# A change to a kernel

A Trainium2 kernel in Tile. Each change is traced through the code before it is run; then its result is given, and at the end why.

## The inputs

From the reference program:

~~~python
D_MODEL = 1024
BATCH = 1
SEQ = 512
DEPTH = 1
DEC_BATCH = 1
DEC_SEQ = 64
PAST_LEN = 512
CHUNK = 64
N_HEADS = 16
KV_HEADS = 4
HEAD_DIM = 64
GROUP = N_HEADS // KV_HEADS
WINDOW = 128
N_WIN_CHUNKS = WINDOW // CHUNK
BAND = WINDOW + CHUNK
CONV_W = 31
D_CONV = D_MODEL
D_FF = ((8 * D_MODEL // 3 + 255) // 256) * 256
NUM_BUCKETS = 32
MAX_DISTANCE = 128
EPS = 1e-6
NEG = -1e30
Q_W = N_HEADS * HEAD_DIM
KV_W = KV_HEADS * HEAD_DIM
IN_W = Q_W + 2 * KV_W + 2 * D_CONV + 2 * D_MODEL
kernel_name = "chunk_causal_hybrid_swa_conformer_step"
_drawn_inputs = setup_inputs
def setup_inputs(seed: int = 0) -> dict:
    key = jax.random.key(seed)
    ks = jax.random.split(key, 32)
    f32 = jnp.float32
    nrm = lambda k, s, sc: jax.random.normal(k, s, f32) * sc
    return {
        "x_prompt": nrm(ks[0], (BATCH, SEQ, D_MODEL), 1.0),
        "x_sample": nrm(ks[1], (DEC_BATCH, DEC_SEQ, D_MODEL), 1.0),
        "cache_k": nrm(ks[2], (DEPTH, DEC_BATCH, WINDOW, KV_HEADS, HEAD_DIM), 1.0),
        "cache_v": nrm(ks[3], (DEPTH, DEC_BATCH, WINDOW, KV_HEADS, HEAD_DIM), 1.0),
        "cache_conv": nrm(ks[4], (DEPTH, DEC_BATCH, CONV_W - 1, D_CONV), 0.5),
        "c_prompt": nrm(ks[5], (BATCH, D_MODEL), 1.0),
        "c_sample": nrm(ks[6], (DEC_BATCH, D_MODEL), 1.0),
        "rel_table": nrm(ks[7], (NUM_BUCKETS, N_HEADS), 0.5),
        "w_ada": nrm(ks[8], (DEPTH, D_MODEL, 6 * D_MODEL), 0.5 * D_MODEL ** -0.5),
        "b_ada": nrm(ks[9], (DEPTH, 6 * D_MODEL), 0.01),
        "norm1_g": 1.0 + nrm(ks[10], (DEPTH, D_MODEL), 0.02),
        "norm2_g": 1.0 + nrm(ks[11], (DEPTH, D_MODEL), 0.02),
        "w_in": nrm(ks[12], (DEPTH, D_MODEL, IN_W), D_MODEL ** -0.5),
        "sink": nrm(ks[13], (DEPTH, N_HEADS), 0.5),
        "w_attn_out": nrm(ks[14], (DEPTH, Q_W, D_MODEL), Q_W ** -0.5),
        "dw_w": nrm(ks[15], (DEPTH, CONV_W, D_CONV), CONV_W ** -0.5),
        "dw_b": nrm(ks[16], (DEPTH, D_CONV), 0.01),
        "conv_ln_g": 1.0 + nrm(ks[17], (DEPTH, D_CONV), 0.02),
        "conv_ln_b": nrm(ks[18], (DEPTH, D_CONV), 0.01),
        "w_conv_out": nrm(ks[19], (DEPTH, D_CONV, D_MODEL), D_CONV ** -0.5),
        "w_out": nrm(ks[20], (DEPTH, D_MODEL, D_MODEL), D_MODEL ** -0.5),
        "w_ffn_up": nrm(ks[21], (DEPTH, D_MODEL, 2 * D_FF), D_MODEL ** -0.5),
        "w_ffn_down": nrm(ks[22], (DEPTH, D_FF, D_MODEL), D_FF ** -0.5),
        "final_g": 1.0 + nrm(ks[23], (D_MODEL,), 0.02),
    }
def setup_inputs(seed=0):
    import zlib
    import numpy as np
    out = dict(_drawn_inputs(seed))
    spreads = {}
    factors = {'rel_table': 5.102,
     'b_ada': 3.868,
     'norm1_g': 2.773,
     'norm2_g': 8.0,
     'sink': 64.0,
     'dw_b': 8.0,
     'conv_ln_g': 23.231,
     'conv_ln_b': 46.683,
     'final_g': 8.078}
    for name, (base, spread) in spreads.items():
        noise = np.random.default_rng([zlib.crc32(name.encode()), seed]).standard_normal(out[name].shape)
        drawn = base * np.exp(spread * noise) if base else spread * noise
        out[name] = __import__('jax').numpy.asarray(drawn.astype(out[name].dtype))
    for name, factor in factors.items():
        out[name] = (out[name] * factor).astype(out[name].dtype)
    return out
~~~

## The kernel

This version passes the check below. Parts that the changes do not touch are left out, as marked.

~~~python
import math
from contextlib import ExitStack, contextmanager
import numpy as np
import concourse.bass as bass
import concourse.tile as tile
from concourse import mybir
from concourse._compat import with_exitstack
from concourse.masks import make_identity
F32 = mybir.dt.float32
BF16 = mybir.dt.bfloat16
F32R = mybir.dt.float32r
AF = mybir.ActivationFunctionType
ALU = mybir.AluOpType
PSUM = bass.MemoryType.PSUM
DRAM = bass.MemoryType.DRAM
P = 128
D = 1024
KT = D // P
NS = 64
NP = 512
NT = NS + NP
CA = 320
CB = NT - CA
HALF = ((0, CA), (CA, NT))
SEG = (((0, NS, 1), (NS, CA, 0)), ((CA, NT, 0),))
NCH = NT // 64
DFF = 2816
FT = DFF // P
CW = 31
HIST = CW - 1
ZW = HIST + NS + HIST + NP
YW = NT + HIST
EPS = 1e-6
WINDOW = 128
BAND = WINDOW + 64
NB_KEYS = WINDOW + NT
NBLK = NB_KEYS // 64
V_N1, V_N2, V_NF, V_LG, V_LB, V_DB, V_BA, V_DW, V_SK, V_CT = 0, 8, 16, 24, 32, 40, 48, 96, 344, 352
V_W = 368
SH1, SC1, GT1, SH2, SC2, GT2 = 0, 8, 16, 24, 32, 40
N_EARLY = 4
SIDE = 5
LOADS = (0, -1, 1, 2, 3, -2, 4, 5, 6, 7)
ROW_SH = (0,)
COL_SH = tuple(k for k in range(KT) if k not in ROW_SH)
ENG = mybir.EngineType
TAPS = [2, 1, 1]
N_GLU = [("g", i) if s == 0 else ("a", i) for i in range(8) for s in range(2)]
N_P0 = [("v", 0), ("k", 0)] + [("q", i) for i in range(4)]
N_P1 = [("v", 1), ("k", 1)] + [("q", 4 + i) for i in range(4)]
N_GA = [("ga", i) for i in range(8)]
N_GB = [("gb", i) for i in range(8)]
N_IN = N_GLU + N_P0 + N_P1 + N_GB[:N_EARLY] + N_GA + N_GB[N_EARLY:]
@with_exitstack
def layer_kernel(ctx: ExitStack, tc: tile.TileContext, a):
    nc = tc.nc
    cp = ctx.enter_context(tc.tile_pool(name="cp", bufs=1))
    ps = ctx.enter_context(tc.tile_pool(name="ps", bufs=1, space=PSUM))
    dr = ctx.enter_context(tc.tile_pool(name="dr", bufs=1, space=DRAM))
    def sb(shape, tag, dt=F32, bufs=1):
        return cp.tile(shape, dt, tag=tag, name=tag, bufs=bufs)
    def bank(tag):
        return ps.tile([P, 512], F32, tag=tag, name=tag)
    def bank2(tag):
        return ps.tile([P, 2, 512], F32, tag=tag, name=tag)
# ... lines 66 to 70 left out
    for g in range(2):
        t = sb([P, D], f"kv{2 + g}")
        (nc.vector if g else nc.gpsimd).memset(t, 0.0)
        nc.sync.dma_start(out=t[0:1], in_=a["crow"][:, D * g : D * g + D])
        crow.append(t)
    ident = sb([P, P], "ident")
    make_identity(nc, ident)
# ... lines 78 to 86 left out
    nc.vector.memset(epsc, EPS)
    def rstd_rows(out, sqs, n, mk, whole=True):
        c = {CA: 80, CB: 128}[n]
        m = n // c
        st = out[:c, 504 : 504 + m]
        rs = sb([P, 4], "rs", bufs=2)[:c, :m]
        dgs = []
        def zero():
            nc.tensor.matmul(st, lhsT=one1[:, :c], rhs=zc[0:1].to_broadcast([1, m]), start=True, stop=False)
        def add(sq, last):
            for j in range(m):
                nc.tensor.matmul(
                    st[:, j : j + 1], lhsT=sq[:, j * c : j * c + c], rhs=ones[:, 0:1], start=False, stop=last and j == m - 1
                )
        def root():
            nc.scalar.activation(out=rs, in_=st, func=AF.Sqrt, bias=epsc[:c])
            nc.vector.reciprocal(out=rs, in_=rs)
            dg = mk()[:c, :n].rearrange("p (j x) -> p j x", x=c)
            dgs.append(dg)
            for j in range(m):
                if j % 2:
                    nc.scalar.activation(out=dg[:, j], in_=ident[:c, :c], func=AF.Copy, scale=rs[:, j : j + 1])
                else:
                    nc.vector.tensor_scalar(out=dg[:, j], in0=ident[:c, :c], scalar1=rs[:, j : j + 1], scalar2=None, op0=ALU.mult)
        def spread():
            for j in range(m):
                nc.tensor.matmul(out[:, j * c : j * c + c], lhsT=one[:c], rhs=dgs[0][:, j], start=True, stop=True)
            return out[:, :n]
# ... lines 115 to 117 left out
        for i, sq in enumerate(sqs):
# ... lines 119 to 121 left out
    def shift_split(x, o, hi, lo, f, h):
        for s0, s1, g in SEG[h]:
            xs = x[:, s0 - o : s1 - o]
            nc.scalar.activation(out=hi[:, s0:s1], in_=xs, func=AF.Identity, bias=ada[:, f, g : g + 1])
            nc.vector.scalar_tensor_tensor(
                out=lo[:, s0:s1], in0=xs, scalar=ada[:, f, g : g + 1], in1=hi[:, s0:s1].bitcast(F32),
                op0=ALU.add, op1=ALU.subtract,
            )
    def vcol(o, i):
        return vec[:, o + i : o + i + 1]
# ... lines 132 to 141 left out
    DCH = ((0, 8), (8, 16), (16, 22))
# ... lines 143 to 146 left out
    for i, (key, _, nk) in enumerate(chunks):
# ... lines 148 to 153 left out
    RAW, SPL = 3, 4
    hold = {}
    def load_raw():
        i = state["raw"]
        key, src, nk = chunks[i]
        t = sb([P, KT, P], "wraw", bufs=RAW)
        nc.sync.dma_start(out=t[:, :nk], in_=src)
        raws[i] = t
        state["raw"] = i + 1
    def split_unit():
        i, key, k0, n = units[state["unit"]]
# ... lines 165 to 173 left out
        nc.scalar.copy(out=hi, in_=src)
        nc.gpsimd.tensor_sub(out=lo, in0=src, in1=hi.bitcast(F32))
        split[key, k0] = (hi, lo)
        state["unit"] += 1
    def weights(key, ahead=2):
        while state["unit"] <= min(len(units) - 1, last_unit[key] + ahead):
            split_unit()
        while state["raw"] < min(len(chunks), units[last_unit[key]][0] + 1 + RAW):
            load_raw()
        def w(k, whole=False):
            hi, lo = split[key, k // 4 * 4]
            return hi.rearrange("p k n -> p (k n)") if whole else (hi[:, k % 4], lo[:, k % 4])
        return w
    def mm3(out, w, k, xh, xl, first, last):
        hi, lo = w(k)
        nc.tensor.matmul(out, lhsT=hi, rhs=xh, start=first, stop=False)
        nc.tensor.matmul(out, lhsT=hi, rhs=xl, start=False, stop=False)
        nc.tensor.matmul(out, lhsT=lo, rhs=xh, start=False, stop=last)
    mmtags = {"l": ["m0", "m1"], "i": 0}
    def mmbank():
        l = mmtags["l"]
        mmtags["i"] += 1
        return bank(l[mmtags["i"] % len(l)])
    def gemm(key, xs, halves=(0, 1)):
        out = []
        for h in halves:
            w = weights(key, 1 + h)
            b = mmbank()
            n = HALF[h][1] - HALF[h][0]
            for k in range(KT):
                xh, xl = xs(k, h)
                mm3(b[:, :n], w, k, xh, xl, k == 0, k == KT - 1)
            out.append(b[:, :n])
        return out
    with tc.tile_pool(name="sp", bufs=1) as sp:
        def st(shape, tag, dt=F32, bufs=1):
            return sp.tile(shape, dt, tag=tag, name=tag, bufs=bufs)
# ... lines 211 to 224 left out
        def load_first(k0):
            for i in range(SIDE):
                nc.sync.dma_start(out=raws[i][:, k0 : k0 + 4], in_=a["w_in"][i][:, k0 : k0 + 4])
        def in_pair(tags):
            return tuple(sb([P, 4, P], t, F32R) for t in tags)
        def in_kv(j):
            t = sb([P, 2, 4, P], f"kv{j}", F32R)
            return t[:, 0], t[:, 1]
# ... lines 233 to 251 left out
        FULL = ((0, NS, 1), (NS, NT, 0))
        cdram = dr.tile([2, D], F32, tag="cdram", name="cdram")
# ... lines 254 to 260 left out
        ssum = sb([P, NT], "gbr0")
        rstd = sb([P, NT], "gbr2")
        def ada_cols(out, wt, cbt, dumps, gs=(0, 1)):
            for g in gs:
                nc.vector.scalar_tensor_tensor(
                    out=dumps[g], in0=wt, scalar=1.0, in1=cbt[:, g], op0=ALU.mult, op1=ALU.mult,
                    accum_out=out[:, g : g + 1],
                )
        def scales(which, src, bias, norm, k0, k1):
            for k in range(k0, k1):
                nc.vector.scalar_tensor_tensor(
                    out=sc_a[:, which, k], in0=src[:, k], scalar=bias[:, k : k + 1],
                    in1=vcol(norm, k).to_broadcast([P, 2]), op0=ALU.add, op1=ALU.mult,
                )
        def ada_col(k, i0, i1):
            if k in ROW_SH:
                return
            for i in range(i0, i1):
                nc.tensor.matmul(
                    cols[:, 2 * k : 2 * k + 2], lhsT=wat[k][1][:, i], rhs=ct[:, i], start=i == 0, stop=i == KT - 1
                )
        def make_t(k):
            for s0, s1, g in FULL:
                nc.vector.scalar_tensor_tensor(
                    out=xt[k][:, s0:s1], in0=xt[k][:, s0:s1], scalar=sc_a[:, 0, k, g : g + 1],
                    in1=rstd[:, s0:s1], op0=ALU.mult, op1=ALU.mult,
                )
        def shift(k):
            f = SH1 + k
            src = cols[:, 2 * k : 2 * k + 2]
            if k in ROW_SH:
                src = ada[:, f]
                ada_cols(src, wat[k][1], cb, dumps)
            nc.vector.tensor_scalar_add(out=ada[:, f], in0=src, scalar1=vcol(V_BA, f))
        def make_h(k):
            f = SH1 + k
            make_t(k)
            for s0, s1, g in FULL:
                nc.scalar.activation(
                    out=hh[k][:, s0:s1], in_=xt[k][:, s0:s1], func=AF.Identity, bias=ada[:, f, g : g + 1]
                )
            for s0, s1, g in FULL:
                nc.vector.scalar_tensor_tensor(
                    out=hl[k][:, s0:s1], in0=xt[k][:, s0:s1], scalar=ada[:, f, g : g + 1],
                    in1=hh[k][:, s0:s1].bitcast(F32), op0=ALU.add, op1=ALU.subtract,
                )
# ... lines 307 to 319 left out
        with tc.manual_schedule(engines={ENG.PE, ENG.DVE, ENG.Activation, ENG.Pool}):
            nc.scalar.activation(out=ct, in_=vec[:, V_CT : V_CT + 16].rearrange("p (k g) -> p k g", g=2), func=AF.Silu)
            nc.vector.tensor_scalar_add(out=bsc, in0=vec[:, V_BA + SC1 : V_BA + SC1 + 8], scalar1=1.0)
            def broadcast(g):
                t = bank2("cva" if g else "sa")
                for j in range(2):
                    nc.tensor.matmul(
                        t[:, j], lhsT=one, rhs=crow[g][:, 512 * j : 512 * j + 512], start=True, stop=True
                    )
                nc.scalar.activation(out=cb[:, g], in_=t.rearrange("p a b -> p (a b)"), func=AF.Silu)
# ... lines 330 to 350 left out
            def keep_up(n):
                for _ in range(n):
                    nc.tensor.matmul(idle, lhsT=zr.to_broadcast([P, P]), rhs=zr.to_broadcast([P, 512]), start=True, stop=True)
            keep_up(6)
            parts_ = [rstd_rows(outs[h], None, c1 - c0, lambda h=h: sb([P, CA], f"gbr{1 - h}" if h else "lsum"), False) for h, (c0, c1) in enumerate(HALF)]
# ... lines 356 to 363 left out
            for h, (c0, c1) in enumerate(HALF):
                nc.scalar.copy(out=rstd[:, c0:c1], in_=parts_[h][2]())
                split_unit()
                if h == 0:
# ... lines 368 to 374 left out
            keep_up(6)
            cva = bank2("cva")
            acc_a = [bank("m0"), bank("m1"), bank("s2"), cva[:, 0], cva[:, 1]]
            acc_b = [tails[:, j // 2, CB * (j % 2) : CB * (j % 2) + CB] for j in range(4)]
            accs = [[acc_a[t][:, :CA], acc_b[t] if t < len(acc_b) else None] for t in range(SIDE)]
            for k in range(KT):
                n = k + 1
                if n < KT:
# ... lines 383 to 385 left out
                    make_h(n)
                between = [(lambda i=i: ada_col(k + 2, i, i + 1)) for i in range(KT)] if k + 2 < KT else []
                for i in range(3):
                    kpass(k, i)
                for _ in range({1: 3, 2: 2}.get(k, 0)):
                    split_unit()
        nc.sync.dma_start(out=cdram.rearrange("g d -> (g d)").unsqueeze(0), in_=cb[0:1].rearrange("p g d -> p (g d)"))
    def hx(k, h):
        c0, c1 = HALF[h]
        return hh[k][:, c0:c1], hl[k][:, c0:c1]
    zt = [sb([P, ZW], f"z{i}") for i in range(8)]
    cc = sb([P, 8, HIST], "gbr1")
    nc.sync.dma_start(out=cc, in_=a["ccT"])
    for i in range(8):
        nc.gpsimd.tensor_copy(out=zt[i][:, 0:HIST], in_=cc[:, i])
        nc.gpsimd.memset(zt[i][:, HIST + NS : 2 * HIST + NS], 0.0)
    ncv = sb([P, 8, 2, HIST], "ncv")
    mid = ctx.enter_context(ExitStack())
    ap_ = mid.enter_context(tc.tile_pool(name="ap", bufs=1))
    def at(shape, tag, dt=F32, bufs=1):
        return ap_.tile(shape, dt, tag=tag, name=tag, bufs=bufs)
    Z_P = 2 * HIST + NS
    sgs = {}
    def evac_g(h, b):
        c0, c1 = HALF[h]
        if h == 0:
            sgs[0] = at([P, NT], "sv")
        nc.scalar.activation(out=sgs[0][:, c0:c1], in_=b, func=AF.Sigmoid)
    def evac_a(i, h, b):
        z, s = zt[i], sgs[0]
        if h == 0:
            nc.vector.tensor_mul(out=z[:, HIST : HIST + NS], in0=b[:, :NS], in1=s[:, :NS])
            nc.vector.tensor_mul(out=z[:, Z_P : Z_P + CA - NS], in0=b[:, NS:CA], in1=s[:, NS:CA])
            nc.gpsimd.tensor_copy(out=ncv[:, i, 1], in_=z[:, NS : NS + HIST])
        else:
            nc.vector.tensor_mul(out=z[:, Z_P + CA - NS : ZW], in0=b, in1=s[:, CA:NT])
            nc.gpsimd.tensor_copy(out=ncv[:, i, 0], in_=z[:, ZW - HIST : ZW])
            if i:
                pending.append(i)
    pending, active = [], []
    cvtags = {"l": ["cva", "sa"]}
    def run_bg(n):
        for _ in range(n):
            while pending and len(active) < len(cvtags["l"]):
                used = [c[2] for c in active]
                tag = [t for t in cvtags["l"] if t not in used]
                if not tag:
                    break
                active.append([pending.pop(0), 0, tag[0]])
            if not active:
                return
            c = active.pop(0)
            conv_tap(*c)
            c[1] += 1
            if c[1] < CW:
                active.append(c)
    cvt = {}
    done = []
    def conv_done(i, acc):
        nc.scalar.copy(out=zt[i][:, 0:NS], in_=acc[:, 0:NS])
        nc.scalar.copy(out=zt[i][:, NS:NT], in_=acc[:, NS + HIST : YW])
        done.append(i)
        if len(done) == 2:
            ln["sum"] = sb([P, NT], "lsum")
            nc.gpsimd.tensor_add(out=ln["sum"], in0=zt[done[0]][:, :NT], in1=zt[i][:, :NT])
        elif len(done) > 2:
            nc.gpsimd.tensor_add(out=ln["sum"], in0=ln["sum"], in1=zt[i][:, :NT])
    ln = {}
    def conv_tap(i, j, tag):
        if j == 0:
            cvt[i] = bank2(tag)
        acc = cvt[i].rearrange("p a b -> p (a b)")[:, :YW]
        src = zt[i][:, j : j + YW]
        w = vcol(V_DW, i * CW + j)
        if j == 0:
            nc.vector.tensor_scalar(out=acc, in0=src, scalar1=w, scalar2=vcol(V_DB, i), op0=ALU.mult, op1=ALU.add)
        else:
            nc.vector.scalar_tensor_tensor(out=acc, in0=src, scalar=w, in1=acc, op0=ALU.mult, op1=ALU.add)
        if j == CW - 1:
            conv_done(i, acc)
    pbg = []
    def run_pbg(n):
        for _ in range(min(n, len(pbg))):
            pbg.pop(0)()
    def pool_tap(i, j):
        src = zt[i][:, j : j + YW]
        w = vcol(V_DW, i * CW + j)
        if j == 0:
            cvt[i] = sb([P, YW], "gbr0")
            nc.scalar.activation(out=cvt[i], in_=src, func=AF.Identity, scale=w, bias=vcol(V_DB, i))
            return
        t = at([P, YW], ("ph", "pl")[j % 2])
        nc.scalar.activation(out=t, in_=src, func=AF.Copy, scale=w)
        nc.gpsimd.tensor_add(out=cvt[i], in0=cvt[i], in1=t)
        if j == CW - 1:
            conv_done(i, cvt[i])
# ... lines 482 to 485 left out
    rb = bank("s2")
    nc.tensor.matmul(rb[0:16, 0:256], lhsT=tab, rhs=oneh, start=True, stop=True)
    rbs = at([16, 255], "bias1", bufs=2)
    nc.scalar.mul(rbs, rb[0:16, 0:255], -1.0)
    rbd = dr.tile([16, 64 * 255], F32, tag="rbd", name="rbd")
    nc.sync.dma_start(
        out=rbd.rearrange("h (q r) -> h q r", r=255),
        in_=rbs.unsqueeze(1).to_broadcast([16, 64, 255]),
    )
    pbg.extend([(lambda t=t: pool_tap(0, t)) for t in range(CW)])
    for t in range(SIDE):
        for h in range(2):
            if accs[t][h] is None:
                continue
            if t % 2:
                evac_a(t // 2, h, accs[t][h])
            else:
                evac_g(h, accs[t][h])
    def proj(kind, i, halves=(0, 1)):
        for h in halves:
            b = gemm(("in", N_IN.index((kind, i))), hx, (h,))[0]
            if kind == "g":
                evac_g(h, b)
            elif kind == "a":
                evac_a(i, h, b)
            elif kind == "k":
                evac_k(i, h, b)
            elif kind == "v":
                evac_v(i, h, b)
            elif kind == "q":
                evac_q(i, h, b)
            else:
                j = i // 2 if kind == "ga" else gbs(i)
                if h == 0 and i % 2 == 0 and (kind == "ga" or i >= N_EARLY):
                    sigs[j] = sb([P, 2, NT], f"kv{j}")
                c0, c1 = HALF[h]
                o = sigs[j][:, i % 2, c0:c1] if j in sigs else None
                if kind == "gb" and i < N_EARLY:
                    if h == 0:
                        gbr[i] = sb([P, YW], f"gbr{i}") if i < 3 else at([P, NT], "sv")
                    nc.scalar.copy(out=gbr[i][:, c0:c1], in_=b)
                elif kind == "ga":
                    nc.scalar.copy(out=o, in_=b)
                else:
                    nc.scalar.activation(out=o, in_=b, func=AF.Sigmoid)
    sigs, gbr = {}, {}
    def gbs(i):
        return 4 + (i // 2 + 2) % 4
    mmtags["l"] = ["m0", "m1", "s2", "s3"]
    proj(*N_GLU[SIDE - 1], (1,))
    for t in N_GLU[SIDE:]:
        proj(*t)
        run_bg(7)
        run_pbg(3)
    ko = sb([P, 2, 192], "ko")
    vo = sb([P, 2, 192], "vo")
    ckv = sb([P, 2, 2, P], "ckv")
    nc.sync.dma_start(out=ckv, in_=a["ckv"])
    nc.sync.dma_start(out=a["o_cache"], in_=a["ckv_tail"])
    qh = [sb([P, NCH, 4, 64], f"qa{p}", F32R) for p in range(2)]
    ql = [sb([P, NCH, 4, 64], f"qa{2 + p}", F32R) for p in range(2)]
    kh, kl, vh, vl = ([None, None] for _ in range(4))
    nsink = at([P, 8], "nsink")
    nc.vector.tensor_scalar_mul(nsink, vec[:, V_SK : V_SK + 8], -1.0)
    def load_bias(p):
        out = []
        for u in range(2):
            t = at([P, 2, BAND], f"bias{u}", bufs=2)
            for i in range(2):
                for s in range(2):
                    hd = (2 * p + s) * 4 + 2 * u + i
                    src = rbd[hd, 63 : 63 + 254 * 64].rearrange("(q r) -> q r", r=254)[:, :BAND]
                    nc.sync.dma_start(out=t[64 * i : 64 * i + 64, s], in_=src)
            out.append(t)
        return out
    def kv_store(p):
        kh[p] = sb([P, 2, NB_KEYS], f"kv{4 * p}", F32R)
        kl[p] = sb([P, 2, NB_KEYS], f"kv{4 * p + 1}", F32R)
        vh[p] = sb([P, NBLK, P], f"kv{4 * p + 2}", F32R)
        vl[p] = sb([P, NBLK, P], f"kv{4 * p + 3}", F32R)
        for t in (kh[p], kl[p]):
            nc.gpsimd.memset(t[0:64, 1].bitcast(F32), 0.0)
            nc.gpsimd.memset(t[64:128, 0].bitcast(F32), 0.0)
        for t in (vh[p], vl[p]):
            nc.gpsimd.memset(t[0:64, :, 64:128].bitcast(F32), 0.0)
            nc.gpsimd.memset(t[64:128, :, 0:64].bitcast(F32), 0.0)
        put_k(p, ckv[:, 0, p], 0)
        put_v(p, ckv[:, 1, p].rearrange("p (j d) -> p j d", d=64), 0, 2, compact=True)
    def put_k(p, src, c0):
        n = src.shape[-1]
        for s in range(2):
            r = slice(64 * s, 64 * s + 64)
            dst = kh[p][r, s, c0 : c0 + n]
            nc.scalar.copy(out=dst, in_=src[r])
            nc.vector.tensor_sub(out=kl[p][r, s, c0 : c0 + n], in0=src[r], in1=dst.bitcast(F32))
    def put_v(p, src, b0, n, compact=False):
        for s in range(2):
            r = slice(64 * s, 64 * s + 64)
            x = src[r] if compact else src[r, :, 64 * s : 64 * s + 64]
            dst = vh[p][r, b0 : b0 + n, 64 * s : 64 * s + 64]
            nc.scalar.copy(out=dst, in_=x)
            nc.vector.tensor_sub(out=vl[p][r, b0 : b0 + n, 64 * s : 64 * s + 64], in0=x, in1=dst.bitcast(F32))
    def evac_kv_out(t, p, h, b):
        if h == 0:
            nc.scalar.copy(out=t[:, p, 0:64], in_=b[:, 0:64])
        else:
            nc.scalar.copy(out=t[:, p, 64:192], in_=b[:, CB - 128 : CB])
    def evac_k(p, h, b):
        put_k(p, b, WINDOW + HALF[h][0])
        evac_kv_out(ko, p, h, b)
    vds = {}
    def evac_v(p, h, b):
        if h == 0:
            vds[0] = at([P, NCH, 2, 64], "sv")
        vd = vds[0]
        c0, c1 = HALF[h][0] // 64, HALF[h][1] // 64
        nc.scalar.copy(
            out=vd[:, c0:c1],
            in_=b.rearrange("p (c t) -> p c t", t=64).unsqueeze(2).to_broadcast([P, c1 - c0, 2, 64]),
        )
        evac_kv_out(vo, p, h, b)
        for c in range(c0, c1, 4):
            late.append(lambda c=c, n=min(4, c1 - c): turn_v(p, vd, c, n))
    late = []
    def turn_v(p, vd, c, n):
        t = bank("s3")
        for x in range(n):
            nc.tensor.transpose(t[:, x * P : (x + 1) * P], vd[:, c + x].rearrange("p a b -> p (a b)"), ident)
        put_v(p, t[:, : n * P].rearrange("p (c x) -> p c x", x=P), 2 + c, n)
    def evac_q(j, h, b):
        p, i = j // 4, j % 4
        c0, c1 = HALF[h]
        src = b.rearrange("p (c t) -> p c t", t=64)
        dh = qh[p][:, c0 // 64 : c1 // 64, i]
        nc.scalar.activation(out=dh, in_=src, func=AF.Copy, scale=-0.125)
        nc.vector.scalar_tensor_tensor(
            out=ql[p][:, c0 // 64 : c1 // 64, i], in0=src, scalar=-0.125, in1=dh.bitcast(F32),
            op0=ALU.mult, op1=ALU.subtract,
        )
    def chunk_range(ch):
        b0 = 0 if ch == 0 else max(3, ch)
        j0 = 0 if ch <= 0 else max(0, 3 - ch)
        return b0, j0
    biases, sps, probs, pts = {}, {}, {}, {}
    def scores(p, ch, u):
        b0, j0 = chunk_range(ch)
        n = (3 - j0) * 64
        o = j0 * 64
        s = bank("s2")
        sv = s[:, : 2 * n].rearrange("p (s k) -> p s k", s=2)
        k0 = b0 * 64
        lh = qh[p][:, ch, 2 * u : 2 * u + 2].rearrange("p a b -> p (a b)")
        ll = ql[p][:, ch, 2 * u : 2 * u + 2].rearrange("p a b -> p (a b)")
        nc.tensor.matmul(sv, lhsT=lh, rhs=kh[p][:, :, k0 : k0 + n], start=True, stop=False)
        nc.tensor.matmul(sv, lhsT=ll, rhs=kh[p][:, :, k0 : k0 + n], start=False, stop=False)
        nc.tensor.matmul(sv, lhsT=lh, rhs=kl[p][:, :, k0 : k0 + n], start=False, stop=True)
        nm = at([P, 2], "nm", bufs=4)
        den = at([P, 2], "den", bufs=4)
        e = at([P, 2, BAND + 1], f"e{u}")
        nc.vector.tensor_copy(out=e[:, :, BAND], in_=nsink[:, 4 * p + 2 * u : 4 * p + 2 * u + 2])
        for x in range(2):
            c = 4 * p + 2 * u + x
            nc.vector.tensor_tensor_reduce(
                out=e[:, x, o:BAND], in0=sv[:, x], in1=biases[p][u][:, x, o:BAND], scale=1.0,
                scalar=nsink[:, c : c + 1], op0=ALU.add, op1=ALU.min, accum_out=nm[:, x : x + 1],
            )
            nc.scalar.activation(
                out=e[:, x, o:], in_=e[:, x, o:], func=AF.Exp, scale=-1.0,
                bias=nm[:, x : x + 1], accum_out=den[:, x : x + 1],
            )
        probs[u] = (e, den)
    def normalise(p, ch, u):
        _, j0 = chunk_range(ch)
        e, den = probs[u]
        pn = at([P, 3, 2, 64], "pn", bufs=2)
        nc.vector.reciprocal(out=den, in_=den)
        for x in range(2):
            nc.gpsimd.tensor_scalar(
                out=pn[:, j0:3, x], in0=e[:, x, j0 * 64 : BAND].rearrange("p (j t) -> p j t", t=64),
                scalar1=den[:, x : x + 1], scalar2=0.0, op0=ALU.mult, op1=ALU.add,
            )
        probs[u] = pn
    def transposes(p, ch, u):
        _, j0 = chunk_range(ch)
        if u == 0:
            pts[0] = bank2("sa").rearrange("p a b -> p (a b)")[:, : 3 * 256].rearrange("p (j u x) -> p j u x", u=2, x=P)
        for j in range(j0, 3):
            nc.tensor.transpose(pts[0][:, j, u], probs[u][:, j].rearrange("p a b -> p (a b)"), ident)
    def parts(ch):
        _, j0 = chunk_range(ch)
        pt = pts[0]
        ph = at([P, 3, 2, P], "ph", F32R)
        pl = at([P, 3, 2, P], "pl", F32R)
        nc.scalar.copy(out=ph[:, j0:3], in_=pt[:, j0:3])
        nc.vector.tensor_sub(out=pl[:, j0:3], in0=pt[:, j0:3], in1=ph[:, j0:3].bitcast(F32))
        return ph, pl
    def values(p, ch, ph, pl):
        b0, j0 = chunk_range(ch)
        o = bank("s3")[:, :256]
        for j in range(j0, 3):
            blk = b0 + j - j0
            hi = ph[:, j].rearrange("p u x -> p (u x)")
            lo = pl[:, j].rearrange("p u x -> p (u x)")
            nc.tensor.matmul(o, lhsT=vh[p][:, blk], rhs=hi, start=j == j0, stop=False)
            nc.tensor.matmul(o, lhsT=vh[p][:, blk], rhs=lo, start=False, stop=False)
            nc.tensor.matmul(o, lhsT=vl[p][:, blk], rhs=hi, start=False, stop=j == 2)
        src = o.rearrange("p (i t) -> p i t", t=64)
        nc.scalar.copy(out=qh[p][:, ch], in_=src)
        nc.vector.tensor_sub(out=ql[p][:, ch], in0=src, in1=qh[p][:, ch].bitcast(F32))
    kv_store(0)
    kv_store(1)
    mmtags["l"] = ["m0", "m1", "s2"]
    for t in N_P0:
        proj(*t)
        if late and t[0] != "v":
            late.pop(0)()
        run_bg(6)
        run_pbg(2)
    mmtags["l"] = ["m0", "m1"]
    cvtags["l"] = ["cva"]
    while any(c[2] == "sa" for c in active):
        run_bg(1)
    run_pbg(len(pbg))
    fill = [(kind, i, (h,)) for kind, i in N_P1 + N_GB[:N_EARLY] + N_GA for h in range(2)]
    for p in range(2):
        biases[p] = load_bias(p)
    steps = [(p, ch, u) for p in range(2) for ch in range(NCH) for u in range(2)]
    rest = [j for j, st_ in enumerate(steps) if st_[2]]
    free = len(steps) - len(fill)
    gaps = [rest[(2 * j + 1) * len(rest) // (2 * free)] for j in range(free)]
    pv = {}
    with tc.manual_schedule(engines={ENG.PE, ENG.DVE, ENG.Activation, ENG.Pool}):
        for j, (p, ch, u) in enumerate(steps):
            last = steps[j - 1] if j else None
            job = fill.pop(0) if j not in gaps else None
            if job:
                weights(("in", N_IN.index(job[:2])), 1 + job[2][0])
            scores(p, ch, u)
            run_bg(TAPS[0])
            normalise(p, ch, u)
            if job:
                proj(*job)
            run_bg(TAPS[1 + u])
            if late and j > 1 and u == 0:
                late.pop(0)()
            if last:
                transposes(*last)
                if last[2]:
                    pv[0] = last[:2] + parts(last[1])
            if u == 1 and j > 1:
                values(*pv.pop(0))
        proj("gb", N_EARLY, (0,))
        transposes(*steps[-1])
        pv[0] = steps[-1][:2] + parts(steps[-1][1])
        proj("gb", N_EARLY, (1,))
        values(*pv.pop(0))
    for i in range(N_EARLY):
        j = gbs(i)
        if i % 2 == 0:
            sigs[j] = sb([P, 2, NT], f"kv{j}")
        nc.scalar.activation(out=sigs[j][:, i % 2], in_=gbr[i][:, :NT], func=AF.Sigmoid)
    nc.sync.dma_start(out=a["o_k"], in_=ko)
    nc.sync.dma_start(out=a["o_v"], in_=vo)
    nc.sync.dma_start(out=a["o_conv"], in_=ncv)
    run_pbg(len(pbg))
    mid.close()
    with tc.tile_pool(name="lp", bufs=1) as lp:
        def lt(shape, tag, dt=F32, bufs=1):
            return lp.tile(shape, dt, tag=tag, name=tag, bufs=bufs)
        cb2 = lt([P, 2, D], "cb2")
        nc.sync.dma_start(out=cb2.rearrange("p g d -> p (g d)"),
                            in_=cdram.rearrange("g d -> (g d)").partition_broadcast(P))
        dump2 = lt([P, D], "dump2", BF16)
        ada_todo = []
        for j, f in enumerate([GT1 + k for k in range(8)] + [SH2 + k for k in range(8)] + [SC2 + k for k in range(8)] + [GT2 + k for k in range(8)]):
            ada_todo.append((KT + len(ROW_SH) + j, f))
        def ada_bg():
            j, f = ada_todo.pop(0)
            t = lt([P, D], "wat2", bufs=2)
            nc.sync.dma_start(out=t, in_=a["w_ada_n"][j])
            ada_cols(ada[:, f], t, cb2, [dump2, dump2])
            nc.vector.tensor_scalar_add(out=ada[:, f], in0=ada[:, f], scalar1=vcol(V_BA, f))
        mmtags["l"] = ["m0", "m1", "s2", "s3"]
        def ln_mean():
            mu = bank2("sa")
            for h, (c0, c1) in enumerate(HALF):
                nc.tensor.matmul(mu[:, h, : c1 - c0], lhsT=ones, rhs=ln["sum"][:, c0:c1], start=True, stop=True)
            ln["mu"] = mu
        def ln_center(i):
            for h, (c0, c1) in enumerate(HALF):
                nc.vector.tensor_sub(out=zt[i][:, c0:c1], in0=zt[i][:, c0:c1], in1=ln["mu"][:, h, : c1 - c0])
            q = lt([P, NT], "ltmp", bufs=2) if 0 < i < 7 else sb([P, NT], "lsum" if i == 0 else "gbr0")
            nc.scalar.activation(out=q, in_=zt[i][:, :NT], func=AF.Square)
            if i % 7 == 0:
                ln.setdefault("sq", []).append(q)
            else:
                nc.gpsimd.tensor_add(out=ln["sq"][0], in0=ln["sq"][0], in1=q)
        def ln_rstd():
            var = bank2("cva")
            ln["r"] = [
                rstd_rows(var[:, h], [t[:, c0:c1] for t in ln["sq"]], c1 - c0, lambda: lt([P, NT], "ltmp", bufs=2))
                for h, (c0, c1) in enumerate(HALF)
            ]
        ch_, cl_ = [None] * 8, [None] * 8
        def ln_out(i):
            ch_[i], cl_[i] = sb([P, NT], f"h{i}", F32R), sb([P, NT], f"h{8 + i}", F32R)
            z = zt[i][:, :NT]
            for h, (c0, c1) in enumerate(HALF):
                nc.vector.tensor_mul(out=z[:, c0:c1], in0=z[:, c0:c1], in1=ln["r"][h])
            g = lt([P, NT], "ltmp", bufs=2)
            nc.scalar.activation(out=g, in_=z, func=AF.Sigmoid, scale=vcol(V_LG, i), bias=vcol(V_LB, i))
            nc.vector.tensor_scalar(out=z, in0=z, scalar1=vcol(V_LG, i), scalar2=vcol(V_LB, i), op0=ALU.mult, op1=ALU.add)
            nc.vector.tensor_mul(out=g, in0=g, in1=z)
            nc.scalar.copy(out=ch_[i], in_=g)
            nc.vector.tensor_sub(out=cl_[i], in0=g, in1=ch_[i].bitcast(F32))
        def att(k, h):
            p, i = k // 4, k % 4
            c0, c1 = HALF[h]
            return qh[p][:, c0 // 64 : c1 // 64, i], ql[p][:, c0 // 64 : c1 // 64, i]
        while pending or active:
            run_bg(1)
        ln_mean()
        for n in range(N_EARLY + 1, 8):
            proj("gb", n)
        for n in range(8):
            ln_center(n)
        ln_rstd()
        for n in range(8):
            b = gemm(("ao", n), att)
            g = sigs[n // 2][:, n % 2]
            nc.scalar.activation(out=g, in_=g, func=AF.Sigmoid)
            for h, (c0, c1) in enumerate(HALF):
                nc.vector.tensor_mul(out=g[:, c0:c1], in0=b[h], in1=g[:, c0:c1])
            ln_out(n)
        for _ in range(8):
            ada_bg()
        def cx(k, h):
            c0, c1 = HALF[h]
            return ch_[k][:, c0:c1], cl_[k][:, c0:c1]
        mq = [sb([P, 4, NT], f"qa{i}", F32R) for i in range(4)]
        mh = [mq[k // 4][:, k % 4] for k in range(8)]
        ml = [mq[2 + k // 4][:, k % 4] for k in range(8)]
        def in_kv(j, part):
            if part == 0:
                kvw[j] = [sb([P, 2, 4, P], f"kv{2 * j + x}", F32R) for x in range(2)]
            return kvw[j][0][:, part], kvw[j][1][:, part]
        kvw = {}
        for j in range(4):
            for part in range(2):
                hold[("wo", 2 + j), 4 * part] = lambda j=j, part=part: in_kv(j, part)
        for n in range(8):
            b = gemm(("co", n), cx)
            ya = sigs[n // 2][:, n % 2]
            g = sigs[gbs(n)][:, n % 2]
            for h, (c0, c1) in enumerate(HALF):
                nc.vector.tensor_mul(out=g[:, c0:c1], in0=b[h], in1=g[:, c0:c1])
                m = lt([P, CA], "ltmp", bufs=2)
                nc.vector.tensor_add(out=m[:, : c1 - c0], in0=ya[:, c0:c1], in1=g[:, c0:c1])
                nc.scalar.copy(out=mh[n][:, c0:c1], in_=m[:, : c1 - c0])
                nc.vector.tensor_sub(out=ml[n][:, c0:c1], in0=m[:, : c1 - c0], in1=mh[n][:, c0:c1].bitcast(F32))
            for _ in range(3):
                ada_bg()
        scales(1, ada[:, SC2 : SC2 + 8], one[:, 0:8], V_N2, 0, 8)
    fp = ctx.enter_context(tc.tile_pool(name="fp", bufs=1))
    def ft(shape, tag, dt=F32, bufs=1):
        if tag.startswith("gbr"):
            return sb(shape, tag, dt)
        return fp.tile(shape, dt, tag=tag, name=tag, bufs=bufs)
    xtags = [f"fx{16 + j}" for j in range(4)] + ["gbr0", "gbr1", "gbr2", "f21"]
    for j in range(2):
        for part in range(2):
            tg = xtags[4 * j + 2 * part : 4 * j + 2 * part + 2]
            hold[("wo", 6 + j), 4 * part] = lambda tg=tg: tuple(ft([P, 4, P], t, F32R) for t in tg)
    x1 = []
    for k in range(8):
        t = sb([P, NT], f"z{k}")
        nc.sync.dma_start(out=t, in_=a["xT"][:, k])
        x1.append(t)
    def mx(k, h):
        c0, c1 = HALF[h]
        return mh[k][:, c0:c1], ml[k][:, c0:c1]
    def residual(n, h, b, kind, ssq, base=None):
        c0, c1 = HALF[h]
        for s0, s1, g in SEG[h]:
            nc.vector.scalar_tensor_tensor(
                out=x1[n][:, s0:s1], in0=b[:, s0 - c0 : s1 - c0], scalar=ada[:, kind + n, g : g + 1],
                in1=x1[n][:, s0:s1], op0=ALU.mult, op1=ALU.add,
            )
        q = sb([P, CA], ("ko", "vo")[h]) if n == 0 else ft([P, CA], "sq", bufs=3)
        nc.scalar.activation(out=q[:, : c1 - c0], in_=x1[n][:, c0:c1], func=AF.Square)
        if n % 7 == 0:
            ssq.append(q)
        else:
            nc.gpsimd.tensor_add(out=ssq[0][:, : c1 - c0], in0=ssq[0][:, : c1 - c0], in1=q[:, : c1 - c0])
    def half_rstd(h, ssq, tag):
        n = HALF[h][1] - HALF[h][0]
        return rstd_rows(bank(tag), [t[:, :n] for t in ssq], n, lambda: sb([P, CA], "lsum"))
    h2 = [sb([P, NT], f"h{i}", F32R) for i in range(16)]
    def make_h2(k, h, r):
        c0, c1 = HALF[h]
        x = ft([P, CA], "xh", bufs=2)
        for s0, s1, g in SEG[h]:
            nc.vector.scalar_tensor_tensor(
                out=x[:, s0 - c0 : s1 - c0], in0=x1[k][:, s0:s1], scalar=sc_a[:, 1, k, g : g + 1],
                in1=r[:, s0 - c0 : s1 - c0], op0=ALU.mult, op1=ALU.mult,
            )
        shift_split(x, c0, h2[k], h2[8 + k], SH2 + k, h)
# ... lines 893 to 902 left out
    def h2x(k, h):
        c0, c1 = HALF[h]
        return h2[k][:, c0:c1], h2[8 + k][:, c0:c1]
    fparts = []
    kvf = {}
    def halves(t):
        return [t[:, :CA], t[:, CA:NT]]
    for i in range(FT):
# ... lines 911 to 920 left out
        elif i < 20:
            t = ft([P, 2, CA], f"fx{i}", F32R)
            fparts.append([[t[:, x], kvf[2 * (i - 16) + x][:, 2 * NT :]] for x in range(2)])
        else:
            fparts.append([halves(ft([P, NT], t, F32R)) for t in xtags[2 * i - 36 : 2 * i - 34]])
    for i in range(FT):
        sil = []
        for h, b in enumerate(gemm(("fg", i), h2x)):
            n = HALF[h][1] - HALF[h][0]
            s = ft([P, CA], "tmp", bufs=3)[:, :n]
            nc.scalar.activation(out=s, in_=b, func=AF.Silu)
            sil.append(s)
        for h, b in enumerate(gemm(("fu", i), h2x)):
            s = sil[h]
            nc.vector.tensor_mul(out=s, in0=b, in1=s)
            nc.scalar.copy(out=fparts[i][0][h], in_=s)
            nc.vector.tensor_sub(out=fparts[i][1][h], in0=s, in1=fparts[i][0][h].bitcast(F32))
    def in_h(j):
        return tuple(sb([P, 4, P], f"h{2 * j + x}", F32R) for x in range(2))
    dn = [(u[1], u[2], u[3]) for u in units if u[1][0] == "fd" and u[1][1] > 0]
    for j, (key, k0, n) in enumerate(dn):
        hold[key, k0] = lambda j=j % 8, n=n: tuple(t[:, :n] for t in in_h(j))
    ssqs = [[], []]
    def down(n, h, ws, k0=0, k1=FT):
        for k in range(k0, k1):
            j = k // 8
            c0, c1 = HALF[h]
            mm3(accs[h][:, : c1 - c0], ws[j], k - 8 * j, fparts[k][0][h], fparts[k][1][h], k == 0, k == FT - 1)
# ... lines 949 to 951 left out
        for h, (c0, c1) in enumerate(HALF):
# ... lines 953 to 955 left out
    accs = [mmbank(), mmbank()]
    rst = [rstd_rows(bank(("cva", "sa")[h]), None, c1 - c0, lambda: ft([P, CA], "xh", bufs=2), False)
           for h, (c0, c1) in enumerate(HALF)]
    def stats(h, i):
        n = HALF[h][1] - HALF[h][0]
        rst[h][0](ssqs[h][i][:, :n], i == 1)
    with tc.manual_schedule(engines={ENG.PE, ENG.DVE, ENG.Activation, ENG.Pool}):
        nc.scalar.activation(out=sb([P, 4], "rs", bufs=2)[:, 0:1], in_=ssqs[0][0][:, 0:1], func=AF.Sqrt)
        down(7, 0, ws)
        residual(7, 0, accs[0][:, :CA], GT2, ssqs[0])
        stats(0, 0)
        down(7, 1, ws, 0, 4)
# ... lines 968 to 970 left out
        down(7, 1, ws, 4, 9)
        r = rst[0][2]()
        for k in range(8):
            nc.vector.scalar_tensor_tensor(
                out=x1[k][:, :CA], in0=x1[k][:, :CA], scalar=vcol(V_NF, k), in1=r, op0=ALU.mult, op1=ALU.mult,
            )
            nc.sync.dma_start(out=a["o_y"][:, k, :CA], in_=x1[k][:, :CA])
        for k in range(5, 7):
            nc.scalar.activation(out=x1[k][:, CA:], in_=x1[k][:, CA:], func=AF.Copy, scale=vcol(V_NF, k))
        down(7, 1, ws, 9, FT)
        residual(7, 1, accs[1][:, :CB], GT2, ssqs[1])
        stats(1, 1)
        rst[1][1]()
        r = rst[1][2]()
        y = sb([P, 8, CB], "qa1")
        rc = ft([P, CA], "xh", bufs=2)[:, :CB]
        nc.scalar.copy(out=rc, in_=r)
        for k in range(5, 7):
            nc.gpsimd.tensor_mul(out=y[:, k], in0=x1[k][:, CA:], in1=rc)
        for k in (0, 1, 2, 3, 4, 7):
            nc.vector.scalar_tensor_tensor(
                out=y[:, k], in0=x1[k][:, CA:], scalar=vcol(V_NF, k), in1=r, op0=ALU.mult, op1=ALU.mult,
            )
            for k0, k1 in {0: [(0, 1)], 2: [(1, 3), (5, 7)], 4: [(3, 5)], 7: [(7, 8)]}.get(k, []):
                nc.sync.dma_start(out=a["o_y"][:, k0:k1, CA:], in_=y[:, k0:k1])
def rel_buckets():
    rel = np.arange(256, dtype=np.int64) - (WINDOW + 63)
    nb, max_exact = 16, 8
    n = np.abs(rel)
    nf = np.maximum(n, 1).astype(np.float32)
    large = max_exact + (
        np.log(nf / np.float32(max_exact)) / np.float32(math.log(128 / max_exact)) * np.float32(nb - max_exact)
    ).astype(np.int32)
    large = np.minimum(large, nb - 1)
    return np.where(rel > 0, nb, 0) + np.where(n < max_exact, n, large)
def kernel(**inputs):
    import concourse.bacc as bacc
    from concourse.bass_utils import run_bass_kernel_spmd
    x = {k: np.asarray(v) for k, v in inputs.items()}
    cat = np.concatenate
    cont = np.ascontiguousarray
    def tiles(w):
        k, n = w.shape
        return cont(w.reshape(k // P, P, n // P, P).transpose(2, 1, 0, 3))
    def cols(v):
        return v.reshape(-1, P).T
# ... lines 1017 to 1022 left out
    order = []
    for kind, i in N_IN:
        order.append(qcols[P * i : P * i + P] if kind == "q" else start[kind] + P * i + np.arange(P))
    w_in_t = tiles(w_in[:, cat(order)])
    w_up = x["w_ffn_up"][0]
# ... lines 1028 to 1054 left out
    ckv_tail = cat([ck[64:].reshape(64, 256), cv[64:].reshape(64, 256)], axis=1)
    onehot = (rel_buckets()[None, :] == np.arange(32)[:, None]).astype(np.float32)
    arrays = {
        "vec": vec, "crow": c.reshape(1, 2 * D), "xT": xT, "w_ada_k": w_ada_k, "w_ada_n": w_ada_n,
# ... lines 1059 to 1070 left out
    for k, v in arrays.items():
        aps[k] = nc.dram_tensor(k, v.shape, mybir.dt.from_np(v.dtype), kind="ExternalInput").ap()
    for k, s in outs.items():
        aps[k] = nc.dram_tensor(k, s, F32, kind="ExternalOutput").ap()
# ... lines 1075 to 1079 left out
    tail = np.asarray(r["o_cache"])
    def kv(o, old):
        t = np.asarray(o).transpose(2, 1, 0).reshape(192, 4, 64)
        new_s = cat([old.reshape(64, 4, 64), t[:64]], axis=0)
        return cont(t[64:])[None, None], new_s[None, None]
# ... lines 1085 to 1091 left out
~~~

## The check

Each version is built for the chip and then run in the instruction-level simulator with its race detector on. The run must end, and the outputs must be finite and agree with the reference within bounds. A version can fail by a data race, a semaphore race, a deadlock, NaN or inf, wrong values, a read of memory that it has not written, or a refusal by the build. The simulator fills memory that was never written with NaN and refuses most reads of bytes that still belong to an earlier tile. Tile gives a tile its slot at its first write; tiles of one tag take their slots in the order in which the code first writes them, while other ready work may be reordered; a deadlock over slots is found when the kernel is built.

## Change 1, to the kernel above

~~~diff
--- before.py
+++ after.py
@@ -983,14 +983,15 @@
         rst[1][1]()
         r = rst[1][2]()
         y = sb([P, 8, CB], "qa1")
-        rc = ft([P, CA], "xh", bufs=2)[:, :CB]
-        nc.scalar.copy(out=rc, in_=r)
-        for k in range(5, 7):
-            nc.gpsimd.tensor_mul(out=y[:, k], in0=x1[k][:, CA:], in1=rc)
         for k in (0, 1, 2, 3, 4, 7):
             nc.vector.scalar_tensor_tensor(
                 out=y[:, k], in0=x1[k][:, CA:], scalar=vcol(V_NF, k), in1=r, op0=ALU.mult, op1=ALU.mult,
             )
+            if k == 0:
+                rc = ft([P, CA], "xh", bufs=2)[:, :CB]
+                nc.scalar.copy(out=rc, in_=r)
+                for k in range(5, 7):
+                    nc.gpsimd.tensor_mul(out=y[:, k], in0=x1[k][:, CA:], in1=rc)
             for k0, k1 in {0: [(0, 1)], 2: [(1, 3), (5, 7)], 4: [(3, 5)], 7: [(7, 8)]}.get(k, []):
                 nc.sync.dma_start(out=a["o_y"][:, k0:k1, CA:], in_=y[:, k0:k1])
 def rel_buckets():
~~~

### Trace

1. The diff has one site, in the closing manual schedule. It removes four lines before the loop `for k in (0, 1, 2, 3, 4, 7)`: the `rc` allocation (tag "xh", bufs=2), `nc.scalar.copy(out=rc, in_=r)`, and two `nc.gpsimd.tensor_mul` into y[:, 5] and y[:, 6]. It adds the same four lines inside that loop under `if k == 0:`, after the vector op for k = 0 and before the line that picks the output DMAs. Touched: y ("qa1"), x1[5], x1[6], the PSUM bank behind r, and the Python name `k`.

2. Slots of "xh". With bufs=2, the diagonals of both `rst` entries come from `lambda: ft([P, CA], "xh", bufs=2)`: one for half 0, one for half 1. `rc` is the third of these, as before, and its first write still follows `rst[1][1]()`. Its slot is that of half 0's diagonal, whose last readers are the matmuls of `rst[0][2]()`, written much earlier on the tensor queue and waiting for nothing later. No cycle of slots arises.

3. Does the PSUM bank of r collide? r is out[:, :256] of the "sa" bank. The k = 0 vector op reads it, then the scalar copy reads it, then the vector op for k = 1 reads it. The Trainium skill's PSUM page says that two engines on one bank and quadrant raise a collision, reads included. Both accesses are of one tile r, and Tile orders same-bank accesses of two engines within a tensor, so the copy waits for k = 0 and k = 1 waits for the copy. The cost is time only.

4. Operands of the moved Pool multiplies: y[:, 5] and y[:, 6] are SBUF, x1[k][:, CA:] is SBUF, rc is SBUF, each 256 wide. No PSUM operand reaches GpSimd. x1[5] and x1[6] were scaled by the scalar engine in the printed `AF.Copy, scale=vcol(V_NF, k)` loop, and half 1 of those tiles was complete by then. rc has its 256 columns written by the copy just above. Every byte read has a writer.

5. Are y[:, 5] and y[:, 6] still written before the DMA (5, 7)? That DMA belongs to trip k = 2, two trips after the Pool ops in code order, so Tile's dependency on y covers it.

6. Now the loop by hand, with the Python name. The moved inner loop is `for k in range(5, 7):`, the same name as the outer variable. First trip: k = 0, the vector op writes y[:, 0], `if k == 0` holds, the inner loop runs with k = 5, then k = 6, and leaves k = 6. Python gives a for loop no scope of its own, so the next line evaluates `.get(k, [])` with k = 6. The dictionary has the keys 0, 2, 4, 7; 6 is absent; the result is the empty list. No DMA is issued for (0, 1).

7. Later trips. The outer loop takes its next value from the tuple's iterator, so k becomes 1: the `if` fails, key 1 is absent, nothing is sent, as intended. k = 2 sends (1, 3) and (5, 7). k = 3 sends nothing. k = 4 sends (3, 5). k = 7 sends (7, 8). Sent slices: 1, 2, 5, 6, 3, 4, 7. Slice 0 is missing; key 0 was its only chance here.

8. Does any other line write o_y[:, 0, CA:]? The half 0 loop stores `a["o_y"][:, k, :CA]`, columns 0 to 319 only. Among the printed lines no other store names o_y. Columns 320 to 575 of feature tile 0 therefore stay unwritten: 128 x 256 elements, tokens 256 to 511 of the prompt for the first 128 features.

9. What do those elements hold? `o_y` is presumably one of the `ExternalOutput` tensors built in a loop from `outs`; the exact entry is left out. The check states that memory never written is filled with NaN. The kernel itself never reads this DRAM region, so no instruction trips over an unwritten read; the host reads the output afterwards. Were the output buffer handed over zeroed, the same elements would be finite and wrong instead.

10. Weighing. Slots, PSUM order, operand legality and the order of y all close. The one fault is certain on every schedule because it is settled while the Python code runs: the shadowed `k` drops the DMA of y[:, 0:1]. The build has nothing to object to, and the run should end. The forecast is non-finite values in the prompt output from the unwritten block, with wrong finite values as the lesser alternative.

Verdict before the run: it produces NaN or inf (chance of passing: 2 in 100).

### Result

The version produced NaN or inf.

~~~text
output 0 (1, 512, 1024): relative error nan (under 2e-2 is asked for); farthest at (0, 256, 0): nan for 3.6667661666870117; 32768 of 524288 elements are not finite
output 1 (1, 64, 1024): relative error 3.747e-06 (under 2e-2 is asked for); farthest at (0, 45, 886): 13.435502052307129 for 13.435790061950684
output 2 (1, 1, 128, 4, 64): relative error 2.360e-06 (under 2e-2 is asked for); farthest at (0, 0, 17, 0, 13): 9.22566032409668 for 9.225726127624512
output 3 (1, 1, 128, 4, 64): relative error 2.392e-06 (under 2e-2 is asked for); farthest at (0, 0, 100, 0, 57): 11.48690128326416 for 11.486974716186523
output 4 (1, 1, 30, 1024): relative error 2.908e-06 (under 2e-2 is asked for); farthest at (0, 0, 2, 668): -7.684963226318359 for -7.685030937194824
output 5 (1, 1, 128, 4, 64): relative error 2.329e-06 (under 2e-2 is asked for); farthest at (0, 0, 119, 3, 57): -8.489368438720703 for -8.489421844482422
output 6 (1, 1, 128, 4, 64): relative error 2.345e-06 (under 2e-2 is asked for); farthest at (0, 0, 119, 3, 42): -10.793147087097168 for -10.793214797973633
output 7 (1, 1, 30, 1024): relative error 2.450e-06 (under 2e-2 is asked for); farthest at (0, 0, 21, 904): 7.458045959472656 for 7.458109378814697
~~~

## Trying a fix

Step 6 found it: the inner `for k in range(5, 7):` leaves `k` at 6, so `.get(k, [])` skips key 0. The 32768 non-finite elements are 128 x 256, and the farthest at (0, 256, 0) is the first prompt token and feature of that unsent block.

~~~diff
--- before.py
+++ after.py
@@ -991,6 +991,6 @@
                 rc = ft([P, CA], "xh", bufs=2)[:, :CB]
                 nc.scalar.copy(out=rc, in_=r)
-                for k in range(5, 7):
-                    nc.gpsimd.tensor_mul(out=y[:, k], in0=x1[k][:, CA:], in1=rc)
+                for kp in range(5, 7):
+                    nc.gpsimd.tensor_mul(out=y[:, kp], in0=x1[kp][:, CA:], in1=rc)
             for k0, k1 in {0: [(0, 1)], 2: [(1, 3), (5, 7)], 4: [(3, 5)], 7: [(7, 8)]}.get(k, []):
                 nc.sync.dma_start(out=a["o_y"][:, k0:k1, CA:], in_=y[:, k0:k1])
~~~

With the inner loop on `kp`, the outer `k` stays 0 at the lookup and the DMA for (0, 1) is issued after the write of y[:, 0]. The scalar copy and the Pool multiplies keep their new place. No tile, slot or count is added; y[:, 5] and y[:, 6] are still written before the DMA (5, 7) at k = 2. The remaining risk is a second fault in the moved order, which seems small because the other seven outputs agree. Chance of passing: 96 in 100.

The patched version passed the check.

The run confirms that renaming the inner loop's variable brings back the missing store and that the moved scalar copy and Pool multiplies pass in their new place; the patched version was not run on a chip. The patch cures the fault, adds no order and keeps all of the change. The other seven outputs, which the forecast leans on, do not contain `y`; this run covers it.

## Why change 1 failed

The deciding rule is Python's scoping of loop names, read from the code: a `for` loop has no scope of its own, so a nested loop on the same name changes what later lines of that trip read. Before the change the Pool loop ended before the outer loop began, and the outer loop then set `k` afresh. A chip would be harmed too: no instruction stores that block, so the host would read whatever the buffer held (not run).

The trace in hindsight. Step 6 decided it: the name `k` is 6 when `.get(k, [])` is evaluated. Steps 7 and 8 give the missing slice and its extent, and both hold.

Step 9 left open whether the unwritten block holds NaN or zeros and leaned on an `outs` entry in left-out lines; the result settles it as NaN. Step 4's claim that half 1 of `x1[5]` and `x1[6]` was complete rested partly on left-out lines. The nan error of output 0 would have hidden wrong finite values there; the patched version passes with the same multiplies on those tiles, which bears the claim out.

To carry over. When a block is moved into a loop body, check whether its own loop variable shares the outer name and whether later lines of the same trip read that name. Then list the output slices actually stored and look for one that has lost its only store.
